# A change to a kernel

A Trainium2 kernel in Tile. Each change is traced through the code before it is run; then its result is given, and at the end why.

## The inputs

From the reference program:

~~~python
D_MODEL = 2048
BATCH = 1
SEQ = 512
DEPTH = 1
H_A = 8
DQK_A = 128
DV_A = 256
D_A = H_A * DV_A
QK_A = H_A * DQK_A
CHUNK = 64
CONV_K = 4
H_B = 16
D_NOPE = 128
D_ROPE = 64
D_HQK = D_NOPE + D_ROPE
D_VB = 128
D_B = H_B * D_VB
Q_LORA = 512
KV_LORA = 512
Q_BLOCK = 128
ROPE_THETA = 10000.0
EPS = 1e-6
NEG_INF = -1e30
SPLIT_SIZES = (QK_A, QK_A, D_A, D_A, H_A, H_A, D_A, Q_LORA, KV_LORA, D_ROPE, D_B, D_MODEL, D_MODEL)
N_IN = sum(SPLIT_SIZES)
kernel_name = "hybrid_mlstm_mla_gated_block"
_drawn_inputs = setup_inputs
def setup_inputs(seed: int = 0) -> dict:
    key = jax.random.key(seed)
    ks = jax.random.split(key, 16)
    f32 = jnp.float32
    def nrm(k, shape, scale):
        return jax.random.normal(k, shape, f32) * scale
    x = nrm(ks[0], (BATCH, SEQ, D_MODEL), 1.0)
    positions = (jax.random.randint(ks[1], (BATCH, 1), 0, 1024, dtype=jnp.int32)
                 + jnp.arange(SEQ, dtype=jnp.int32)[None, :])
    norm_g = 1.0 + nrm(ks[2], (DEPTH, D_MODEL), 0.02)
    w_in = nrm(ks[3], (DEPTH, D_MODEL, N_IN), D_MODEL ** -0.5)
    kb1, kb2 = jax.random.split(ks[4])
    gate_bias = jnp.concatenate([nrm(kb1, (DEPTH, H_A), 0.1),
                                 jnp.linspace(3.0, 6.0, H_A, dtype=f32)[None, :] + nrm(kb2, (DEPTH, H_A), 0.1)], axis=-1)
    conv_w = nrm(ks[5], (DEPTH, CONV_K, 2 * QK_A), CONV_K ** -0.5)
    mlstm_norm_g = 1.0 + nrm(ks[6], (DEPTH, D_A), 0.02)
    w_a = nrm(ks[7], (DEPTH, D_A, D_MODEL), D_A ** -0.5)
    q_lat_g = 1.0 + nrm(ks[8], (DEPTH, Q_LORA), 0.02)
    kv_lat_g = 1.0 + nrm(ks[9], (DEPTH, KV_LORA), 0.02)
    w_uq = nrm(ks[10], (DEPTH, Q_LORA, H_B * D_HQK), Q_LORA ** -0.5)
    w_ukv = nrm(ks[11], (DEPTH, KV_LORA, H_B * (D_NOPE + D_VB)), KV_LORA ** -0.5)
    q_norm_g = 1.0 + nrm(ks[12], (DEPTH, D_HQK), 0.02)
    k_norm_g = 1.0 + nrm(ks[13], (DEPTH, D_HQK), 0.02)
    w_b = nrm(ks[14], (DEPTH, D_B, D_MODEL), D_B ** -0.5)
    w_out = nrm(ks[15], (DEPTH, D_MODEL, D_MODEL), D_MODEL ** -0.5)
    return {"x": x, "positions": positions, "norm_g": norm_g, "w_in": w_in, "gate_bias": gate_bias,
            "conv_w": conv_w, "mlstm_norm_g": mlstm_norm_g, "w_a": w_a, "q_lat_g": q_lat_g,
            "kv_lat_g": kv_lat_g, "w_uq": w_uq, "w_ukv": w_ukv, "q_norm_g": q_norm_g,
            "k_norm_g": k_norm_g, "w_b": w_b, "w_out": w_out}
def setup_inputs(seed=0):
    import zlib
    import numpy as np
    out = dict(_drawn_inputs(seed))
    spreads = {}
    factors = {'norm_g': 7.557,
     'mlstm_norm_g': 8.0,
     'q_lat_g': 8.0,
     'kv_lat_g': 8.0,
     'q_norm_g': 8.0,
     'k_norm_g': 8.0}
    for name, (base, spread) in spreads.items():
        noise = np.random.default_rng([zlib.crc32(name.encode()), seed]).standard_normal(out[name].shape)
        drawn = base * np.exp(spread * noise) if base else spread * noise
        out[name] = __import__('jax').numpy.asarray(drawn.astype(out[name].dtype))
    for name, factor in factors.items():
        out[name] = (out[name] * factor).astype(out[name].dtype)
    return out
~~~

## The kernel

This version passes the check below. Parts that the changes do not touch are left out, as marked.

~~~python
# ... lines 1 to 6 stand in the diff
from concourse import mybir
from concourse._compat import with_exitstack
F32 = mybir.dt.float32
F32R = mybir.dt.float32r
BF16 = mybir.dt.bfloat16
I32 = mybir.dt.int32
AF = mybir.ActivationFunctionType
ALU = mybir.AluOpType
AX = mybir.AxisListType
P = 128
S = 512
T = S // P
D = 2048
KD = D // P
EPS = 1e-6
MASKED = -1e30
H_A, DK_A, DV_A = 8, 128, 256
H_B, DN, DR, DVB = 16, 128, 64, 128
DHQ = DN + DR
LORA = 512
KL = LORA // P
OFF_QA, OFF_KA, OFF_VA, OFF_OA, OFF_IF, OFF_ZA = 0, 1024, 2048, 4096, 6144, 6160
# ... lines 29 to 35 stand in the diff
    ctx: ExitStack,
    tc: tile.TileContext,
    x, positions, norm_g, w_in, gate_bias, conv_w, mlstm_norm_g, w_a,
    q_lat_g, kv_lat_g, w_uq, w_ukv, q_norm_g, k_norm_g, w_b, w_out,
    ident_c, tri_c, mask_c, freq_c,
    out,
):
    nc = tc.nc
    V, A, G, PE, SP = nc.vector, nc.scalar, nc.gpsimd, nc.tensor, nc.sync
    cst = ctx.enter_context(tc.tile_pool(name="cst", bufs=1))
    sp = ctx.enter_context(tc.tile_pool(name="sp", bufs=4))
    tp = ctx.enter_context(tc.tile_pool(name="tp", bufs=NB_T))
    pa = ctx.enter_context(tc.tile_pool(name="pa", bufs=NB_ACC, space=bass.MemoryType.PSUM))
    pb = ctx.enter_context(tc.tile_pool(name="pb", bufs=NB_AUX, space=bass.MemoryType.PSUM))
    dp = ctx.enter_context(tc.tile_pool(name="dp", bufs=1, space=bass.MemoryType.DRAM))
    cst.tile([P, 168], F32, tag="pad", name="pad")
    pools = {}
    def open_pool(name, side="left"):
        guard = tc.tile_pool(name=name, bufs=1, side=side, reuse_waits="tile")
        pools[name] = (guard, guard.__enter__())
        return pools[name][1]
    def close_pool(name):
        pools.pop(name)[0].__exit__(None, None, None)
    uid = [0]
    def nm(s):
        uid[0] += 1
        return f"{s}_{uid[0]}"
# ... lines 63 to 65 left out
    def big(shape, dt, name):
        p, n = big_pool[name in EARLY and len(big_pool) > 1]
        return p.tile(shape, dt, tag="big", name=nm(name), bufs=n)
    def tmp(n, name, dt=F32):
        return tp.tile([P, 516], dt, tag="tmp", name=nm(name))[:, :n]
    def small(shape, name, bufs=None):
        return sp.tile(shape, F32, tag=name, name=nm(name), bufs=bufs)
    def acc():
        return pa.tile([P, 512], F32, tag="acc", name=nm("acc"))
    def aux():
        return pb.tile([P, 512], F32, tag="aux", name=nm("aux"))
    def f32(ap):
        return ap.bitcast(F32)
    def split(dst_hi, dst_lo, src):
        hi = A.copy(dst_hi, src)
        lo = V.tensor_tensor(dst_lo, src, f32(dst_hi), ALU.subtract)
        return hi, lo
    def split_scaled(dst_hi, dst_lo, src, scale):
        A.activation(dst_hi, src, AF.Copy, scale=scale)
        V.scalar_tensor_tensor(dst_lo, src, scale, f32(dst_hi), ALU.mult, ALU.subtract)
    def mm3(ps, lh, ll, rh, rl, start, stop):
        PE.matmul(ps, lh, rh, start=start, stop=False)
        PE.matmul(ps, lh, rl, start=False, stop=False)
        PE.matmul(ps, ll, rh, start=False, stop=stop)
# ... lines 90 to 104 left out
    def behind_weights():
        return tc.issue_after(low[0].ins)
    def load_w(src, col, width, kn, first=0):
        per = max(1, 512 // width)
        hi = lo = None
        for i in range(kn):
            k = (i + first) % kn
            if k % per == 0:
                wp = wpool[0]
                raw = wp.tile([P, per, width], F32, tag="raw", name=nm("raw"), bufs=NB_RAW)
                loads[0] = SP.dma_start(
                    raw,
                    src[k * P:(k + per) * P, col:col + width].rearrange("(r p) c -> p r c", p=P),
                )
                hi = wp.tile([P, per, width], F32R, tag="whi", name=nm("whi"), bufs=NB_W)
                lo = wp.tile([P, per, width], F32R, tag="wlo", name=nm("wlo"), bufs=NB_L)
                with ExitStack() as held:
                    if hold[0]:
                        hold[0] -= 1
                        behind_parts(held)
                    low[0] = split(hi, lo, raw)[1]
            yield hi[:, k % per, :], lo[:, k % per, :]
    later = []
# ... lines 128 to 130 left out
    def proj_tok(weights, width, lhs, kn, evac):
        ps = [acc() for _ in range(T)]
        for k, (wh, wl) in enumerate(weights):
            lh, ll = lhs(k)
            for t in range(T):
                mm3(ps[t][:, :width], lh[:, t * P:(t + 1) * P], ll[:, t * P:(t + 1) * P], wh, wl,
                    k == 0, k == kn - 1)
            run_later()
            if k < kn - 1:
                yield T * 3 * width
        for t in range(T):
            evac(t, ps[t][:, :width])
        yield T * 3 * width
    def proj_ch(weights, nsub, rhs, kn, evac):
        ps = [acc() for _ in range(nsub)]
        for k, (wh, wl) in enumerate(weights):
            rh, rl = rhs(k)
            for s in range(nsub):
                mm3(ps[s], wh[:, s * P:(s + 1) * P], wl[:, s * P:(s + 1) * P], rh, rl,
                    k == 0, k == kn - 1)
            run_later()
            if k < kn - 1:
                yield nsub * 3 * S
        for s in range(nsub):
            evac(s, ps[s])
        yield nsub * 3 * S
    def drain(gen):
        for _ in gen:
            pass
    def weave(main, filler):
        for want in main:
            while want > 0:
                got = next(filler, None)
                if got is None:
                    break
                want -= got
    sap = open_pool("sap")
    h8p = open_pool("h8p", "right")
# ... lines 169 to 182 left out
    H8 = KD // 2
    hN, a11, sh, sl, whole = {}, [], [], [], {}
    def make_h(k):
        xr = x_in.pop(k)
        ps = aux()
        for t in range(T):
            PE.transpose(ps[:, t * P:(t + 1) * P], xr[:, t, :], ident)
        hi = hp.tile([P, S], F32R, tag=f"hh{k}", name=nm("hh"))
        lo = hp.tile([P, S], F32R, tag=f"hl{k}", name=nm("hl"))
# ... lines 192 to 213 left out
    def evac_c(g):
        def evac(t, ps):
            q, kv = cq_d[t // 2][:, t % 2, :], ckv_d[t // 2][:, t % 2, :]
            cc = tmp(368, "cc")
            copy = A.copy(cc, ps)
            if g == 2:
                copies.append(copy)
            if g == 0:
                A.dma_start(q[:, 0:368], cc)
            elif g == 1:
                A.dma_start(q[:, 368:512], cc[:, 0:144])
                A.dma_start(kv[:, 0:224], cc[:, 144:368])
            else:
                A.dma_start(kv[:, 224:512], cc[:, 0:288])
                V.tensor_copy(misc[:, t, :], ps[:, 288:368])
        return evac
    def load_c(col, gates):
        wp, n = wpool[0], 352 if gates else 368
        for k in range(KD):
            raw = wp.tile([P, 384], F32, tag="raw", name=nm("raw"), bufs=NB_RAW - 1)
            loads[0] = SP.dma_start(raw[:, :n], w_in[k * P:(k + 1) * P, col:col + n])
            hi = wp.tile([P, 384], F32R, tag="whi", name=nm("whi"), bufs=NB_W)
            lo = wp.tile([P, 384], F32R, tag="wlo", name=nm("wlo"), bufs=NB_L)
# ... lines 237 to 240 left out
    drain(proj_tok(load_c(OFF_C, False), 368, get_h, KD, evac_c(0)))
# ... lines 242 to 252 left out
        ps = aux()
# ... lines 254 to 259 left out
    def build(j):
# ... lines 261 to 264 left out
        def parts():
# ... lines 266 to 270 left out
            hi = h8p.tile([P, S], F32R, tag=f"h8h{j}", name=nm("h8h"))
            lo = h8p.tile([P, S], F32R, tag=f"h8l{j}", name=nm("h8l"))
# ... lines 273 to 283 left out
        def split_sums():
            for spill in spills:
                SP.dma_start(*spill)
            hi = sap.tile([P, 4, 256], F32R, tag=f"sh{j}", name=nm("sh"))
            lo = sap.tile([P, 4, 256], F32R, tag=f"sl{j}", name=nm("sl"))
# ... lines 289 to 308 left out
    cw = const([P, KD, 4], F32, "cw")
# ... lines 310 to 324 left out
    ] + [(cw[:, :, j], conv_w[0, j, :].rearrange("(k p) -> p k", p=P)) for j in range(4)]
    for _ in proj_tok(load_c(OFF_C + 368, False), 368, get_h, KD, evac_c(1)):
        with tc.issue_after(loads[0].ins):
            for _ in range(2):
                if small_loads:
                    SP.dma_start(*small_loads.pop(0))
    G.tensor_scalar(mgh, mgh, 0.5, None, ALU.mult)
    latT = [[], []]
    def latent(i, src, gain):
        c = [big([P, 2, 512], F32, "c") for _ in range(2)]
        for n in range(2):
            SP.dma_start(c[n], src[n])
        yield
        for k in range(KL):
            ps = aux()
            for t in range(T):
                PE.transpose(ps[:, t * P:(t + 1) * P], c[t // 2][:, t % 2, k * P:(k + 1) * P], ident)
            lt = big([P, 2, S], F32R, "lat")
            split_scaled(lt[:, 0, :], lt[:, 1, :], ps, gain[:, k:k + 1])
            latT[i].append((lt[:, 0, :], lt[:, 1, :]))
            yield 2000
    drain(proj_tok(load_c(OFF_C + 736, True), 368, get_h, KD, evac_c(2)))
    close_pool("wpc")
    close_pool("hp")
    v_d = [[dp.tile([P, T, 512], F32, tag=f"v{n}{i}", name=f"v{n}{i}") for n in "hl"] for i in range(4)]
    o_d, z_d, ga_g, gb_g = [
        [dp.tile([P, T, 512], F32, tag=f"{n}{i}", name=f"{n}{i}") for i in range(4)] for n in ("od", "zd", "gga", "ggb")]
    def tanh_out(dst):
        def done(t, src, inner):
            o = src if inner else tmp(512, "ot")
            A.activation(o, src, AF.Tanh, scale=0.5)
            A.dma_start(dst[:, t, :], o)
        return done
    def silu_out(dst):
        def done(t, src, inner):
            o = tmp(512, "ot")
            A.activation(o, src, AF.Tanh, scale=0.5)
# ... lines 362 to 367 stand in the diff
            split(hi, lo, src)
            A.dma_start(dst[0][:, t, :], f32(hi))
            A.dma_start(dst[1][:, t, :], f32(lo))
        return done
    def strassen(jobs, comb):
        count = [0]
        def load(src, row, col, ring):
            if ring:
                q = count[0] % NB_RING
                count[0] += 1
                raw = st["rra" if q < NB_RING - 1 else "rrb"].tile([P, 2, 512], F32, tag=f"rr{q}", name=nm("rr"))
            else:
                raw = st["rx"].tile([P, 2, 512], F32, tag="rx", name=nm("rx"), bufs=NB_X)
            SP.dma_start(raw, src[row:row + 256, col:col + 512].rearrange("(r p) c -> p r c", p=P))
            return raw
        half = H8 * P
        def prep(c, p, j):
            src, col = c["src"], c["col"]
            x, ring = c["x"], c["ring"]
            row = j * 256
            def minus(dst, a, b):
                V.tensor_tensor(dst, a, b, ALU.subtract)
            if p == 0:
                x[j] = load(src, row, col, False)
            elif p == 1:
                ring[0, j] = load(src, row, col + 512, True)
                minus(x[j], ring[0, j], x[j])
            elif p == 2:
                ring[1, j] = load(src, half + row, col + 512, True)
                minus(x[j], ring[1, j], x[j])
            elif p == 4:
                minus(ring[1, j], ring[1, j], ring[0, j])
            elif p == 5:
                ring[2, j] = load(src, half + row, col, True)
            elif p == 6:
                minus(x[j], x[j], ring[2, j])
        def part(c, p, j):
            w = c["ring"][1 if p in (3, 4) else 2, j] if p in (3, 4, 5) else c["x"][j]
            hi = st["wh"].tile([P, 2, 512], F32R, tag="sthi", name=nm("wh"), bufs=NB_HI)
            lo = st["wl"].tile([P, 2, 512], F32R, tag="stlo", name=nm("wl"), bufs=NB_LO)
            marks[:] = split(hi, lo, w)
            c["w"] = c.get("w", []) + [(hi, lo)]
        def mult(c, p, j):
            ps = c["ps"]
            if j == 0:
                if p == 0:
                    ps["a"] = [acc(), acc()]
                elif p == 1:
                    ps["c"] = [acc(), acc()]
                elif p in (2, 6):
                    ps["b"] = [aux(), aux()]
                elif p == 4:
                    ps["d"] = [acc(), aux()]
            out = ps["acbcdab"[p]]
            hi, lo = c["w"].pop(0)
# ... lines 423 to 429 stand in the diff
                    PE.matmul(out[i], lh[:, tok], hi[:, n, :], start=first, stop=False, skip_group_check=cont)
                    PE.matmul(out[i], lh[:, tok], lo[:, n, :], start=False, stop=False, skip_group_check=cont)
                    PE.matmul(out[i], ll[:, tok], hi[:, n, :], start=False, stop=k == H8 - 1, skip_group_check=cont)
        def finish(c, p):
            ps, outs = c["ps"], c["outs"]
            def keep(name, src):
                c[name] = st["s15"].tile([P, 2, 512], F32, tag=name, name=nm(name))
                later.extend(lambda i=i: A.copy(c[name][:, i, :], src[i]) for i in range(2))
            def summed(i, t, n, a, b, op):
                o = tmp(512, "co")
                V.tensor_tensor(o, a, b, op)
                outs[n](t, o, True)
            if p == 0:
                keep("s1", ps["a"])
            elif p == 1:
                keep("s5", ps["c"])
            elif p in (2, 4):
                u, src = c["s1"], ps["b" if p == 2 else "d"]
                later.extend(lambda i=i: V.tensor_tensor(u[:, i, :], src[i], u[:, i, :], ALU.add) for i in range(2))
                if p == 4:
                    later.extend(lambda i=i: summed(i, 2 + i, 1, c["s5"][:, i, :], u[:, i, :], ALU.add) for i in range(2))
            elif p == 3:
                later.extend(lambda i=i: summed(i, i, 1, ps["c"][i], c["s1"][:, i, :], ALU.add) for i in range(2))
            elif p == 5:
                later.extend(lambda i=i: outs[0](i, ps["a"][i], False) for i in range(2))
# ... lines 455 to 462 stand in the diff
        part(*steps[0])
        for i in copies:
            tc.add_manual_dep(i.ins, marks[0].ins.name, in_turn, reason="first weights before the copies")
        for n, s in enumerate(steps):
            if n + 2 < len(steps):
                prep(*steps[n + 2])
            if n + 1 < len(steps):
                part(*steps[n + 1])
            mult(*s)
            run_later()
            if s[2] == H8 // 2 - 1:
                finish(s[0], s[1])
            yield 12 * 512
    def comb_h(p, k):
        while len(a11 if p == 0 else sh) <= k:
            run_later()
        if p == 0:
            return a11[k][:, 0, :], a11[k][:, 1, :]
        if p in (5, 6):
            n = slice((p - 5) * 256, (p - 4) * 256)
            return tuple(x[:, n] for x in hN[H8 + k])
        n = {1: 0, 2: 1, 3: 3, 4: 2}[p]
        return sh[k][:, n, :], sl[k][:, n, :]
# ... lines 486 to 495 stand in the diff
    ssr = const([P, T], F32, "ssr")
    krope = const([P, T, DR], F32, "krope")
    def rope_setup():
        V.tensor_copy(pos_f, pos_i)
        jq, z2, sn, cs = [rB[:, a * P:(a + 1) * P] for a in range(4)]
        angf, cosf = [wg_raw.rearrange("p k c -> p (k c)")[:, a * P:(a + 1) * P] for a in range(2)]
# ... lines 502 to 510 left out
        rest = math.pi / 2
        parts = []
        for _ in range(4):
            m, e = math.frexp(rest)
            part = math.floor(m * 64) / 64 * 2.0 ** e
            parts.append(part)
            rest -= part
        parts.append(rest)
        for part in parts:
            V.scalar_tensor_tensor(angf, jq, -part, angf, ALU.mult, ALU.add)
# ... lines 521 to 532 left out
        V.tensor_scalar(cs, z2, CC[0], None, ALU.mult)
# ... lines 534 to 592 left out
    def normalised(src):
# ... lines 594 to 609 left out
        for _ in range(4):
            yield
        for t in range(T):
# ... lines 613 to 617 left out
            SP.dma_start(src[t // 2][:, t % 2, :], x)
    side = chain(rope_setup(), normalised(cq_d), normalised(ckv_d))
    lats = [latent(i, src, gain) for i, (src, gain) in enumerate(((cq_d, qlg), (ckv_d, kvlg)))]
    last = 28 * len(jobs) - 9
    for n, _ in enumerate(strassen(jobs, comb_h)):
        if n == last:
            close_pool("sap")
            wpool[0] = open_pool("wp")
            big_pool.extend((None, (open_pool("bpa"), NB_A)))
            for lat in lats:
                next(lat)
        elif n >= 28:
            with ExitStack() as held:
                behind_parts(held)
                next(side, None)
    assert next(side, None) is None
    hold[0] = 3
    while later:
        run_later()
    for n in reversed(STP):
        close_pool(n)
    big_pool[0] = (open_pool("bpb"), NB_B)
    htp = open_pool("htp", "right")
    for k in range(H8):
        ht = htp.tile([P, 2, S], F32R, tag=f"ht{k}", name=nm("ht"))
        SP.dma_start(f32(ht), htop_d[k])
        hN[k] = (ht[:, 0, :], ht[:, 1, :])
    def load_h(col):
        return load_w(w_in, col, 256, KD, first=H8)
    def get_n(k):
        return hN[(k + H8) % KD]
# ... lines 649 to 654 stand in the diff
        def evac_q(t, ps):
            pv = ps.rearrange("p (u f) -> p u f", u=2)
            A.copy(qn[:, t], pv[:, :, 0:DN])
            V.tensor_copy(qr[:, t], pv[:, :, DN:DHQ])
            for u in range(2):
                A.activation(junk[:, :DHQ], pv[:, u, :], AF.Square, accum_out=ss[:, 0, t, u:u + 1])
        yield from proj_tok(load_w(w_uq, p * 384, 384, KL), 384, lambda k: latT[0][k], KL, evac_q)
        kn = big([P, T, 2, DN], F32, "kn")
        vh = big([P, T, 2, DVB], F32R, "vh")
        vl = big([P, T, 2, DVB], F32R, "vl")
        def evac_kv(t, ps):
            pv = ps.rearrange("p (u w f) -> p u w f", u=2, w=2)
            V.tensor_copy(kn[:, t], pv[:, :, 0, :])
            split(vh[:, t], vl[:, t], pv[:, :, 1, :])
            for u in range(2):
                A.activation(junk[:, :DN], pv[:, u, 0, :], AF.Square, accum_out=ss[:, 1, t, u:u + 1])
        yield from proj_tok(load_w(w_ukv, p * 512, 512, KL), 512, lambda k: latT[1][k], KL, evac_kv)
        ms = small([P, 2, T, 2], "ms")
        V.tensor_tensor(ss[:, 1], ss[:, 1], ssr.unsqueeze(2).broadcast_to([P, T, 2]), ALU.add)
        V.tensor_scalar(ms, ss, 1.0 / DHQ, EPS, ALU.mult, ALU.add)
        rs = small([P, 2, T, 2], "rs")
        rsqrt(rs.rearrange("p a t u -> p (a t u)"), ms.rearrange("p a t u -> p (a t u)"), 16)
        srq = small([P, T, 2], "srq")
        G.tensor_scalar(srq, rs[:, 0], DHQ ** -0.5, None, ALU.mult)
        qro = tmp(512, "qro").rearrange("p (t u f) -> p t u f", t=T, u=2)
        qrt = tmp(512, "qrt").rearrange("p (t u f) -> p t u f", t=T, u=2)
        def ub(tab):
            return tab.unsqueeze(2).broadcast_to([P, T, 2, tab.shape[-1]])
        G.tensor_tensor(qro, qr, ub(rqa), ALU.mult)
        G.tensor_tensor(qrt[:, :, :, 0:32], qr[:, :, :, 32:64], ub(rqb[:, :, 0:32]), ALU.mult)
        G.tensor_tensor(qrt[:, :, :, 32:64], qr[:, :, :, 0:32], ub(rqb[:, :, 32:64]), ALU.mult)
        G.tensor_tensor(qro, qro, qrt, ALU.add)
        krs = tmp(512, "krs").rearrange("p (t u f) -> p t u f", t=T, u=2)
# ... lines 688 to 700 stand in the diff
        ps = {}
        for name in ("qro", "krs"):
            ps[name] = aux()
            for t in range(T):
                PE.transpose(ps[name][:, t * P:(t + 1) * P], c[name][:, t].rearrange("p u f -> p (u f)"), ident)
        q = c["qst"] = big([P, 2, S], F32R, "qst")
        hi = c["krh"] = big([P, 2, S], F32R, "krh")
        lo = c["krl"] = big([P, 2, S], F32R, "krl")
        for u in range(2):
            own, other = halves(u)
            G.memset(f32(lo[other, u, :]), 0.0)
            split(q[own, u, :], q[other, u, :], ps["qro"][own])
            split(hi[own, u, :], lo[own, u, :], ps["krs"][own])
            G.tensor_copy(hi[other, u, :], f32(hi[own, u, :]))
    def transposed(src, scale, name):
        ps = aux()
        for t in range(T):
            PE.transpose(ps[:, t * P:(t + 1) * P], src(t), ident)
        o = big([P, 2, S], F32R, name)
        if scale is None:
            split(o[:, 0, :], o[:, 1, :], ps)
        else:
            split_scaled(o[:, 0, :], o[:, 1, :], ps, scale)
        return o
    def scores(c, u, i):
        h = c[u]
        n = max(256, (i + 1) * P)
        ib = slice(i * P, (i + 1) * P)
        qnT, knT, qst, krh, krl = h["qnT"], h["knT"], c["qst"], c["krh"], c["krl"]
        ps = aux()
        mm3(ps[:, :n], qnT[:, 0, ib], qnT[:, 1, ib], knT[:, 0, :n], knT[:, 1, :n], True, False)
        PE.matmul(ps[:, :n], qst[:, u, ib], krh[:, u, :n], start=False, stop=False)
        PE.matmul(ps[:, :n], qst[:, u, ib], krl[:, u, :n], start=False, stop=True)
# ... lines 734 to 744 left out
    def probs_t(c, u, i):
# ... lines 746 to 753 left out
        ps = aux()
        for j in range(i + 1):
            PE.transpose(ps[:, j * P:(j + 1) * P], pr[:, j * P:(j + 1) * P], ident)
        pv = ps.rearrange("p (j i) -> p j i", i=P)
        na = min(2, i + 1)
        split(pt_a[0][:, 0:na, ib], pt_a[1][:, 0:na, ib], pv[:, 0:na, :])
        if i >= 2:
            nb = i - 1
            ob = slice(i * P - 256, i * P - 256 + P)
            split(pt_b[:, 0, 0:nb, ob], pt_b[:, 1, 0:nb, ob], pv[:, 2:2 + nb, :])
    def values(p, c, u):
# ... lines 765 to 774 left out
        go = tmp(512, "go")
        V.tensor_tensor(go, po, c["gz"][:, u, :], ALU.mult)
        SP.dma_start(gb_d[p][:, u, :], go)
    def pair_attn(p, c):
        for u in range(2):
            c[u] = dict(
                qnT=transposed(lambda t: c["qn"][:, t, u, :], gqn[:, 0:1], "qnT"),
                knT=transposed(lambda t: c["kn"][:, t, u, :], gkn[:, 0:1], "knT"),
            )
            if u == 0:
                rope_operands(c)
        yield KEYS_AHEAD
        for step in ("S00 S01", "X00 S02", "X01 S03", "X02 S10", "X03 S11", "O0 X10 S12", "X11 S13", "X12", "X13", "O1"):
            for w in step.split():
                u = int(w[1])
                if w[0] == "S":
                    scores(c, u, int(w[2]))
# ... lines 792 to 798 stand in the diff
    G.memset(f32(nT), 0.0)
    pick = const([P, 8], F32R, "pick")
    G.memset(f32(pick), 0.0)
    G.tensor_copy(pick[0:8, :], ident[0:8, 0:8])
    G.tensor_copy(pick[32:40, :], ident[32:40, 32:40])
    emm = const([P, T, 8], F32, "emm")
    ab = const([P, T, T, 8], F32, "ab")
    def mlstm_gates():
        gt = small([P, T, 16], "gt", bufs=1)
# ... lines 808 to 810 left out
        e = small([P, T, 8], "lg_e", bufs=1)
        V.scalar_tensor_tensor(e, fp, -1.0, fp, ALU.mult, ALU.max)
        A.activation(e, e, AF.Exp, scale=-1.0)
        zq = small([P, T, 8], "lg_z", bufs=1)
# ... lines 815 to 817 left out
        wq = small([P, T, 8], "lg_w", bufs=1)
# ... lines 819 to 827 left out
        lfT = tmp(512, "lfT")[:8, :]
        iT = tmp(512, "iT")[:8, :]
        mT = tmp(512, "mT")[:8, :]
        ps = aux()
        ps2 = aux()
        for t in range(T):
            PE.transpose(ps[:8, t * P:(t + 1) * P], lf[:, t, :], ident)
            PE.transpose(ps2[:8, t * P:(t + 1) * P], gt[:, t, 0:8], ident)
# ... lines 836 to 839 left out
        ps = aux()
        for t in range(T):
            PE.matmul(ps[:8, t * P:(t + 1) * P], lf[:, t, :], tri, start=True, stop=True)
        V.tensor_tensor(iT, mT, ps[:8, :], ALU.subtract)
        split(nT[0:8, :], nT[32:40, :], iT)
        yield 4000
        ps = aux()
        lff = lf.rearrange("p t h -> p (t h)")
        PE.matmul(ps[:, 0:32], tri, lff, start=True, stop=True)
        PE.matmul(ps[:, 32:64], ones, lff, start=True, stop=True)
        for t in range(T):
            PE.transpose(ps[:, 64 + 8 * t:72 + 8 * t], mT[:, t * P:(t + 1) * P], ident[:8, :8])
        gs = const([P, T, 8], F32, "gs")
        V.tensor_copy(gs.rearrange("p t h -> p (t h)"), ps[:, 32:64])
        A.activation(emm.rearrange("p t h -> p (t h)"), ps[:, 64:96], AF.Exp, scale=-1.0)
        for j in range(T):
# ... lines 856 to 907 stand in the diff
        G.memset(f32(vh[:, :, 256:257]), 1.0)
        G.memset(f32(vh[:, :, 257:258]), 0.0)
        SP.dma_start(f32(vh[:, :, 0:256]), v_d[h // 2][0][:, :, cols])
        yield
        vl = c["vl"] = big([P, T, 288], F32R, "vl")
        G.memset(f32(vl[:, :, 256:258]), 0.0)
        SP.dma_start(f32(vl[:, :, 0:256]), v_d[h // 2][1][:, :, cols])
        yield
        to = big([P, T, 256], F32, "to")
        SP.dma_start(to, o_d[h // 2][:, :, cols])
        yield
        og = c["og"] = big([P, T, 256], F32, "og")
        SP.dma_start(og, z_d[h // 2][:, :, cols])
        yield
        yield
        yield
        with behind_weights():
            V.scalar_tensor_tensor(og, to, 1.0, og, ALU.add, ALU.mult)
    def head_mlstm(h, c):
        qT, kT, vh, vl = (c[n] for n in ("qT", "kT", "vh", "vl"))
        pn = aux()
        PE.matmul(pn, pick[:, h:h + 1].broadcast_to([P, P]), nT, start=True, stop=True)
        wd_a = big([P, 2, S], F32, "wda")
        wd_b = big([P, 2, 256], F32, "wdb")
        pt_a = [big([P, 2, S], F32R, "sta") for _ in range(2)]
        pt_b = big([P, 2, 2, 256], F32R, "stb")
        def dst(j):
# ... lines 935 to 938 left out
        for j in range(T):
            wd, sh, sl = dst(j)
            n = S - j * P
            V.tensor_scalar(wd[:, 0:P], pn[:, j * P:(j + 1) * P], ab[:, j, j, h:h + 1], None, ALU.max)
            for i in range(j, T):
                o = (i - j) * P
                A.activation(wd[:, o:o + P], wd[:, 0:P] if i == j else pn[:, i * P:(i + 1) * P], AF.Exp,
# ... lines 946 to 952 left out
            split(sh, sl, wd)
            yield MLSTM_STEP
        num = big([P, T, 288], F32, "num")
        ss = small([P, T], "ssn")
        for i in range(T):
            ps = aux()
            for j in range(i + 1):
                _, sh, sl = dst(j)
                o = slice((i - j) * P, (i - j + 1) * P)
                mm3(ps[:, :258], sh[:, o], sl[:, o], vh[:, j, 0:258], vl[:, j, 0:258], j == 0, j == i)
            A.copy(num[:, i, 0:258], ps[:, :258])
            A.activation(junk[:, :256], ps[:, :256], AF.Square, accum_out=ss[:, i:i + 1])
            yield MLSTM_STEP
# ... lines 966 to 977 left out
    def head_scale(h, c):
        num, rs, og = (c[n] for n in ("num", "rs", "og"))
        with behind_weights():
            for t in range(T):
                V.scalar_tensor_tensor(og[:, t, :], num[:, t, 0:256], rs[:, t:t + 1], og[:, t, :], ALU.mult, ALU.mult)
    def head_out(h, c):
        for s in range(2):
            ps = aux()
            for t in range(T):
                PE.transpose(ps[:, t * P:(t + 1) * P], c["og"][:, t, s * P:(s + 1) * P], ident)
            go = tmp(512, "go")
# ... lines 989 to 1076 stand in the diff
    def transpose_y(k):
        ps = aux()
        for t in range(T):
            PE.transpose(ps[:, t * P:(t + 1) * P], u_t[k // 4][:, t, (k % 4) * P:(k % 4 + 1) * P], ident)
        y = gp.tile([P, 2, S], F32R, tag="g", name=nm("y"), bufs=16)
        split(y[:, 0, :], y[:, 1, :], ps)
        yT[k] = (y[:, 0, :], y[:, 1, :])
    for d in range(4):
        th = g2p.tile([P, T, 512], F32, tag="gate", name=nm("gate"), bufs=1)
        SP.dma_start(th, ga_g[d])
        def evac_a(t, ps, th=th, u=u_t[d]):
            V.scalar_tensor_tensor(th[:, t, :], th[:, t, :], 1.0, ps, ALU.add, ALU.mult)
            V.tensor_tensor(u[:, t, :], u[:, t, :], th[:, t, :], ALU.add)
        drain(proj_tok(load_w(w_a, d * 512, 512, KD), 512, get_ga, KD, evac_a))
        later.extend(lambda k=k: transpose_y(k) for k in range(4 * d, 4 * d + 4))
    def get_y(k):
        while k not in yT:
            run_later()
        return yT[k]
    for c0, width in ((0, 512), (512, 512), (1024, 512), (1536, 256), (1792, 256)):
        nb = slice(c0, c0 + width)
        def evac_out(t, ps, nb=nb):
            xo = tmp(nb.stop - nb.start, "xo")
            SP.dma_start(xo, x[0, t * P:(t + 1) * P, nb])
            V.scalar_tensor_tensor(xo, ps, 0.25, xo, ALU.mult, ALU.add)
            SP.dma_start(out[0, t * P:(t + 1) * P, nb], xo)
        drain(proj_tok(load_w(w_out, c0, width, KD), width, get_y, KD, evac_out))
    for name in ("g2p", "wp", "up", "gp"):
        close_pool(name)
_INS = ["x", "positions", "norm_g", "w_in", "gate_bias", "conv_w", "mlstm_norm_g", "w_a",
        "q_lat_g", "kv_lat_g", "w_uq", "w_ukv", "q_norm_g", "k_norm_g", "w_b", "w_out"]
_STACKED = {"w_in", "w_a", "w_uq", "w_ukv", "w_b", "w_out"}
# ... lines 1109 to 1118 left out
def kernel(**inputs):
# ... lines 1120 to 1129 left out
    for name, a in arrays.items():
        args.append(nc.dram_tensor(name, a.shape, mybir.dt.from_np(a.dtype), kind="ExternalInput").ap())
    args.append(nc.dram_tensor("out_0", (1, S, D), F32, kind="ExternalOutput").ap())
# ... lines 1133 to 1136 left out
~~~

## The check

Each version is built for the chip and then run in the instruction-level simulator with its race detector on. The run must end, and the outputs must be finite and agree with the reference within bounds. A version can fail by a data race, a semaphore race, a deadlock, NaN or inf, wrong values, a read of memory that it has not written, or a refusal by the build. The simulator fills memory that was never written with NaN and refuses most reads of bytes that still belong to an earlier tile. Tile gives a tile its slot at its first write; tiles of one tag take their slots in the order in which the code first writes them, while other ready work may be reordered; a deadlock over slots is found when the kernel is built. The race detector takes semaphore waits and drains, with what follows from them, as order. Queue order serves between TensorE's matmuls and transposes, except in the row-tile case below; on another engine it does not order a compute instruction's write after an earlier compute instruction's read, whatever the distance. It also counts as data races, when nothing orders them, two engines on one PSUM bank and 32-partition quadrant, reads included; two matmuls from different row tiles of one tiling mode into one bank and quadrant; and two Pool instructions in which different Q7 cores both read or both write the same 16 partitions, the cores being counted from each operand's start partition. A wait on an engine's compute instruction covers its earlier compute instructions. Most reads of SBUF or PSUM bytes last written under another tensor's name are refused, padding included.

## Change 1, to the kernel above

~~~diff
--- before.py
+++ after.py
@@ -1,6 +1,6 @@
 import math
 from contextlib import ExitStack
-from itertools import chain
+from itertools import chain, islice
 import numpy as np
 import concourse.bass as bass
 import concourse.tile as tile
@@ -29,7 +29,7 @@
 OFF_C, OFF_ZB, OFF_GA, OFF_GB = 8208, 9296, 11344, 13392
 NB_RAW, NB_W, NB_L, NB_A, NB_B, NB_HEAD, NB_T, NB_ACC, NB_AUX = 4, 3, 2, 15, 12, 17, 6, 5, 3
 NB_X, NB_RING, NB_HI, NB_LO = 5, 8, 3, 2
-KEYS_AHEAD, ATTN_STEP, MLSTM_STEP, OUT_AHEAD, G_AHEAD, CONV_WAIT = 8000, 7800, 6000, 10000, 6, 8
+KEYS_AHEAD, ATTN_STEP, MLSTM_STEP, OUT_AHEAD, G_AHEAD = 8000, 7800, 4500, 8000, 6
 EARLY = {"lat", "c", "gz", "vh", "vl", "rope", "rk"}
 @with_exitstack
 def hybrid_kernel(
@@ -362,6 +362,14 @@
             V.scalar_tensor_tensor(o, o, 1.0, src, ALU.add, ALU.mult)
             A.dma_start(dst[:, t, :], o)
         return done
+    def silu_out_ch(dst):
+        def done(t, src, inner):
+            o = tmp(512, "ot")
+            A.activation(o, src, AF.Tanh, scale=0.5)
+            V.scalar_tensor_tensor(o, o, 1.0, src, ALU.add, ALU.mult)
+            n = (t // 2) * 256
+            A.dma_start(dst[t % 2][:, :, n:n + 256], o.rearrange("p (s c) -> p s c", s=2))
+        return done
     def split_out(dst):
         def done(t, src, inner):
             hi, lo = tmp(512, "oh", F32R), tmp(512, "ol", F32R)
@@ -423,7 +431,13 @@
             for n in range(2):
                 k = 2 * j + n
                 lh, ll = comb(p, k)
-                for i in range(2):
+                for i in range(4 if c["ch"] else 0):
+                    o, ch = out[i // 2][:, (i % 2) * 256:(i % 2 + 1) * 256], slice(i * P, (i + 1) * P)
+                    first = k == 0 and p not in (3, 5) and i % 2 == 0
+                    PE.matmul(o, hi[:, n, ch], lh, start=first, stop=False, skip_group_check=True)
+                    PE.matmul(o, hi[:, n, ch], ll, start=False, stop=False, skip_group_check=True)
+                    PE.matmul(o, lo[:, n, ch], lh, start=False, stop=k == H8 - 1, skip_group_check=True)
+                for i in range(0 if c["ch"] else 2):
                     tok = slice(i * P, (i + 1) * P)
                     first = k == 0 and p not in (3, 5)
                     cont = p in (3, 5)
@@ -455,8 +469,8 @@
             else:
                 later.extend(lambda i=i: summed(i, 2 + i, 0, c["s1"][:, i, :], ps["b"][i], ALU.subtract) for i in range(2))
         steps = []
-        for src, col, outs in jobs:
-            c = dict(src=src, col=col, outs=outs, x={}, ring={}, ps={})
+        for src, col, outs, ch in jobs:
+            c = dict(src=src, col=col, outs=outs, ch=ch, x={}, ring={}, ps={})
             steps += [(c, p, j) for p in range(7) for j in range(H8 // 2)]
         prep(*steps[0])
         prep(*steps[1])
@@ -486,10 +500,12 @@
     STP = ("rra", "rx", "wl", "wh", "rrb", "s15")
     st = {n: open_pool(n, "right") for n in STP}
     jobs = []
+    gz_d = [dp.tile([P, 2, S], F32, tag=f"gz{p}", name=f"gz{p}") for p in range(8)]
+    gz_pairs = [gz_d[2 * i:2 * i + 2] for i in range(4)]
     for off, dst, kind in ((OFF_OA, o_d, tanh_out), (OFF_ZA, z_d, silu_out), (OFF_GA, ga_g, tanh_out),
-                           (OFF_GB, gb_g, tanh_out), (OFF_VA, v_d, split_out)):
+                           (OFF_GB, gb_g, tanh_out), (OFF_ZB, gz_pairs, silu_out_ch), (OFF_VA, v_d, split_out)):
         for i in range(2):
-            jobs.append((w_in, off + 1024 * i, [kind(dst[2 * i]), kind(dst[2 * i + 1])]))
+            jobs.append((w_in, off + 1024 * i, [kind(dst[2 * i]), kind(dst[2 * i + 1])], off == OFF_ZB))
     pos_f = const([P, T], F32, "pos_f")
     rq = const([P, 2, T, DR], F32, "rq")
     rqa, rqb = rq[:, 0], rq[:, 1]
@@ -649,6 +665,8 @@
     gb_d = [dp.tile([P, 2, S], F32, tag=f"gb{p}", name=f"gb{p}") for p in range(8)]
     ga_d = [dp.tile([P, 2, S], F32, tag=f"ga{p}", name=f"ga{p}") for p in range(8)]
     def pair_proj(p, c):
+        c["gz"] = big([P, 2, S], F32, "gz")
+        SP.dma_start(c["gz"], gz_d[p])
         qn = big([P, T, 2, DN], F32, "qn")
         qr = tmp(512, "qr").rearrange("p (t u f) -> p t u f", t=T, u=2)
         ss = small([P, 2, T, 2], "ss")
@@ -688,13 +706,14 @@
         G.tensor_tensor(krs, ub(krope), rs[:, 1].unsqueeze(3).broadcast_to([P, T, 2, DR]), ALU.mult)
         G.tensor_tensor(kn, kn, rs[:, 1].unsqueeze(3).broadcast_to([P, T, 2, DN]), ALU.mult)
         c.update(qn=qn, kn=kn, vh=vh, vl=vl, qro=qro, krs=krs, srq=srq)
-    def pair_gate(p, c):
-        gz = c["gz"] = big([P, 2, S], F32, "gz")
+    qk_d = [dp.tile([P, 2, S], F32, tag=f"qk{h}", name=f"qk{h}") for h in range(H_A)]
+    def block_qk(n):
+        p, odd = divmod(n, 2)
         def evac(s, ps):
-            th = tmp(512, "th")
-            A.activation(th, ps, AF.Tanh, scale=0.5)
-            V.scalar_tensor_tensor(gz[:, s, :], th, 1.0, ps, ALU.add, ALU.mult)
-        yield from proj_ch(load_h(OFF_ZB + p * 256), 2, get_n, KD, evac)
+            x = tmp(512, "xq")
+            A.copy(x, ps)
+            A.dma_start(qk_d[2 * p + s][:, odd, :], x)
+        yield from proj_ch(load_h((OFF_KA if odd else OFF_QA) + p * 256), 2, get_n, KD, evac)
     def halves(u):
         return slice(u * 64, u * 64 + 64), slice(64 - u * 64, 128 - u * 64)
     def rope_operands(c):
@@ -792,7 +811,6 @@
                 elif w[0] == "X":
                     probs_t(c, u, int(w[2]))
                 else:
-                    drain(gates[p] or ())
                     values(p, c, u)
             yield ATTN_STEP
     nT = const([P, S], F32R, "nT")
@@ -856,52 +874,105 @@
             V.tensor_tensor(ab[:, j, j, :], ip[:, j, :], ps[:, 8 * j:8 * j + 8], ALU.subtract)
             for i in range(j + 1, T):
                 V.tensor_tensor(ab[:, j, i, :], ab[:, j, i - 1, :], gs[:, i - 1, :], ALU.add)
+    def reload(src, pool, dst):
+        g = []
+        def fetch():
+            p, n = divmod(len(g), 2)
+            g.append(pool.tile([P, 2, S], F32R, tag="g", name=nm("g"), bufs=16))
+            SP.dma_start(f32(g[-1][:, 1, :]), src[p][:, n, :])
+        for _ in range(G_AHEAD):
+            fetch()
+        yield
+        for k in range(KD):
+            if len(g) < KD:
+                fetch()
+            split(g[k][:, 0, :], g[k][:, 1, :], f32(g[k][:, 1, :]))
+            dst.append((g[k][:, 0, :], g[k][:, 1, :]))
+            yield
+    def lazily(g, rest):
+        def get(k):
+            while k + 1 >= len(g) and len(g) < KD:
+                next(rest)
+            return g[k]
+        return get
+    u_t = []
+    def out_b(d):
+        def evac(t, ps):
+            u = u_t[d]
+            V.scalar_tensor_tensor(u[:, t, :], u[:, t, :], 1.0, ps, ALU.add, ALU.mult)
+        for k, want in enumerate(proj_tok(load_w(w_b, d * 512, 512, KD), 512, get_gb, KD, evac)):
+            if k == H8:
+                u_t.append(pools["up"][1].tile([P, T, 512], F32, tag=f"u{d}", name=f"u{d}"))
+                SP.dma_start(u_t[d], gb_g[d])
+            yield want
     cs = [dict() for _ in range(8)]
-    first = pair_gate(0, cs[0])
-    weave(chain(*lats), first)
-    drain(first)
+    blocks = [block_qk(n) for n in range(8)]
+    weave(chain(*lats), blocks[0])
+    drain(blocks[0])
     drain(pair_proj(0, cs[0]))
-    second = pair_gate(1, cs[1])
-    weave(mlstm_gates(), second)
-    drain(second)
-    gates = [None, None] + [pair_gate(p, cs[p]) for p in range(2, 8)]
-    for p in range(8):
-        proj = pair_proj(p + 1, cs[p + 1]) if p < 7 else iter(())
-        weave(pair_attn(p, cs[p]), chain(gates[p] or (), proj, *gates[max(2, p + 1):p + 3]))
-        drain(proj)
+    weave(mlstm_gates(), blocks[1])
+    drain(blocks[1])
+    del blocks[:2]
+    begun = []
+    def ahead(only_begun=False):
+        while blocks and (begun or not only_begun):
+            begun[:] = [True]
+            for want in blocks[0]:
+                yield want
+            del blocks[0], begun[:]
+    for p in range(7):
+        proj = pair_proj(p + 1, cs[p + 1])
+        first = chain(ahead(True), proj)
+        weave(pair_attn(p, cs[p]), chain(first, ahead()))
+        drain(first)
         cs[p] = None
+    drain(ahead())
+    close_pool("htp")
+    close_pool("h8p")
+    gp = open_pool("gp", "right")
+    gB = []
+    rest = reload(gb_d, gp, gB)
+    next(rest)
+    get_gb = lazily(gB, rest)
+    filler = chain(*(out_b(d) for d in range(4)))
+    weave(pair_attn(7, cs[7]), islice(filler, 7))
     close_pool("bpb")
     close_pool("bpa")
     big_pool[:] = [(open_pool("bph"), NB_HEAD)]
-    def conv_qk(p, base, blk, res, wait):
-        def evac(s, ps):
-            k = blk + 2 * p + s
+    open_pool("up", "right")
+    def head_conv(h, c):
+        xs, parts = [], []
+        for n in range(2):
             xp = tmp(516, "xp")
             G.memset(xp[:, 0:3], 0.0)
-            A.copy(xp[:, 3:515], ps)
+            SP.dma_start(xp[:, 3:515], qk_d[h][:, n, :])
+            xs.append(xp)
+        def conv(n):
+            xp, k = xs[n], 8 * n + h
             o = big([P, 2, S], F32R, "qkT")
-            b = []
+            c["kT" if n else "qT"] = o
+            b = tmp(512, "cv")
             def taps(j0, j1):
                 for j in range(j0, j1):
-                    V.scalar_tensor_tensor(b[0], xp[:, j:j + S], cw[:, k, j:j + 1], b[0], ALU.mult, ALU.add)
-            def first():
-                b.extend((tmp(512, "cv"), tmp(512, "th")))
-                with behind_weights():
-                    V.tensor_scalar(b[0], xp[:, 3:515], cw[:, k, 3:4], None, ALU.mult)
-                    taps(0, 1)
-            def second():
-                taps(1, 3)
-                A.activation(b[1], b[0], AF.Tanh, scale=0.5)
-            def third():
-                V.scalar_tensor_tensor(b[0], b[1], 1.0, b[0], ALU.add, ALU.mult)
-                A.copy(o[:, 0, :], b[0])
-            def fourth():
-                V.tensor_tensor(o[:, 1, :], b[0], f32(o[:, 0, :]), ALU.subtract)
-            if s == 0:
-                later.extend([lambda: None] * wait)
-            later.extend((first, second, third, fourth))
-            res.append(o)
-        yield from proj_ch(load_h(base + p * 256), 2, get_n, KD, evac)
+                    V.scalar_tensor_tensor(b, xp[:, j:j + S], cw[:, k, j:j + 1], b, ALU.mult, ALU.add)
+            with behind_weights():
+                V.tensor_scalar(b, xp[:, 3:515], cw[:, k, 3:4], None, ALU.mult)
+                taps(0, 1)
+            yield
+            taps(1, 3)
+            th = xp[:, 0:512]
+            A.activation(th, b, AF.Tanh, scale=0.5)
+            yield
+            V.scalar_tensor_tensor(b, th, 1.0, b, ALU.add, ALU.mult)
+            A.copy(o[:, 0, :], b)
+            yield
+            V.tensor_tensor(o[:, 1, :], b, f32(o[:, 0, :]), ALU.subtract)
+            yield
+        q, k = conv(0), conv(1)
+        for turn in ((), (), (), (q,), (q, k), (q, k), (q, k), (k,)):
+            for part in turn:
+                next(part)
+            yield
     def head_load(h, c):
         cols = slice((h % 2) * 256, (h % 2 + 1) * 256)
         vh = c["vh"] = big([P, T, 288], F32R, "vh")
@@ -989,88 +1060,37 @@
             A.activation(go, ps, AF.Copy, scale=mgh[:, 2 * h + s:2 * h + s + 1])
             SP.dma_start(ga_d[h][:, s, :], go)
         hs[h] = None
-    def block_qk(n, wait=CONV_WAIT):
-        p, res = n // 2, []
-        yield from conv_qk(p, *((OFF_KA, 8) if n % 2 else (OFF_QA, 0)), res, wait)
-        for u in range(2):
-            hs[2 * p + u]["kT" if n % 2 else "qT"] = res[u]
     hs = [dict() for _ in range(H_A)]
-    for n in range(3):
-        drain(block_qk(n, 0))
-    drain(head_load(0, hs[0]))
-    def reload(src, pool, dst):
-        g = []
-        def fetch():
-            p, n = divmod(len(g), 2)
-            g.append(pool.tile([P, 2, S], F32R, tag="g", name=nm("g"), bufs=16))
-            SP.dma_start(f32(g[-1][:, 1, :]), src[p][:, n, :])
-        for _ in range(G_AHEAD):
-            fetch()
-        yield
-        for k in range(KD):
-            if len(g) < KD:
-                fetch()
-            split(g[k][:, 0, :], g[k][:, 1, :], f32(g[k][:, 1, :]))
-            dst.append((g[k][:, 0, :], g[k][:, 1, :]))
-            yield
-    def lazily(g, rest):
-        def get(k):
-            while k + 1 >= len(g) and len(g) < KD:
-                next(rest)
-            return g[k]
-        return get
-    u_t = []
-    def out_b(d):
-        u = up.tile([P, T, 512], F32, tag=f"u{d}", name=f"u{d}")
-        SP.dma_start(u, gb_g[d])
-        u_t.append(u)
-        def evac(t, ps):
-            V.scalar_tensor_tensor(u[:, t, :], u[:, t, :], 1.0, ps, ALU.add, ALU.mult)
-        yield from proj_tok(load_w(w_b, d * 512, 512, KD), 512, get_gb, KD, evac)
     def heads():
         for h in range(H_A):
-            ahead = head_load(h + 1, hs[h + 1]) if h + 1 < H_A else iter(())
+            conv = ahead = iter(())
+            if h + 1 < H_A:
+                conv, ahead = head_conv(h + 1, hs[h + 1]), head_load(h + 1, hs[h + 1])
             for n, want in enumerate(head_mlstm(h, hs[h])):
+                next(conv, None)
                 next(ahead, None)
                 if h and n == 4:
                     head_scale(h - 1, hs[h - 1])
                 if h and n == 6:
                     head_out(h - 1, hs[h - 1])
                 yield want
+            drain(conv)
             drain(ahead)
-            yield None
         for _ in range(2):
             yield OUT_AHEAD
         head_scale(H_A - 1, hs[H_A - 1])
         for _ in range(2):
             yield OUT_AHEAD
         head_out(H_A - 1, hs[H_A - 1])
-    filler = block_qk(3)
-    done = 0
-    for want in heads():
-        if want is not None:
-            weave([want], filler)
-            continue
-        done += 1
-        if done < 5:
-            drain(filler)
-            filler = block_qk(done + 3, CONV_WAIT if done < 4 else 0)
-        elif done == 5:
-            drain(filler)
-            close_pool("htp")
-            close_pool("h8p")
-            gp = open_pool("gp", "right")
-            up = open_pool("up", "right")
-            gB = []
-            rest = reload(gb_d, gp, gB)
-            next(rest)
-            get_gb = lazily(gB, rest)
-            filler = chain(out_b(0), out_b(1))
-    drain(filler)
+    start = head_conv(0, hs[0])
+    for load in head_load(0, hs[0]):
+        next(start)
+        next(filler)
+    drain(start)
+    weave(heads(), filler)
     close_pool("bph")
     g2p = open_pool("g2p")
-    for d in range(2, 4):
-        drain(out_b(d))
+    drain(filler)
     gA = []
     get_ga = lazily(gA, reload(ga_d, g2p, gA))
     yT = {}
~~~

### Trace

1. Hunks in order.
 - `islice` is imported. `CONV_WAIT` is dropped, `MLSTM_STEP` becomes 4500 and `OUT_AHEAD` 8000.
 - `silu_out_ch` is new: a tmp tile and a DMA into the `gz` DRAM tiles.
 - `mult` gains a channel-major branch: four 256-column outputs in two PSUM banks.
 - Jobs carry `ch`; two ZB jobs are added, and `gz_d`.
 - `pair_proj` loads `gz` into the `big` tag. `pair_gate` becomes `block_qk`, writing `qk_d`. The gate drain goes.
 - `reload`, `lazily` and `out_b` move up; `u_t` is now allocated at `k == H8`.
 - The attention loop uses `blocks`/`begun`/`ahead`. `gp` opens before pair 7.
 - `head_conv` replaces `conv_qk`. `heads` and its driver are rewritten.

2. Channel-major product. `o = out[i // 2][:, (i % 2) * 256:...]`, stationary `hi[:, n, ch]` [128,128], moving `lh`, which the token branch slices as two 128-token pieces, so 256 tokens. For i=0 and 1 the output is bank 0, columns 0:256 and 256:512; for i=2 and 3, bank 1. Does the missing start at i=1 accumulate stale data? At k=0, i=0 starts, and the Trainium skill's PSUM page says `first_mm` clears the bits of the whole 2 KiB bank on the written quadrants. So i=1 finds clear bits and overwrites, then adds. No second start comes to that bank to clear i=0's bits. For p=3 and p=5 nothing starts, and the sums continue on `c` and `a`, whose bits p=1 and p=0 set. All writes are full K=128 matmuls, so row tiles do not differ.

3. Does the layout reach `gz_d` correctly? Bank index i now means a pair of 128-channel blocks, and `t = 2*tokenhalf + i`. `dst[t % 2]` picks the pair and `(t // 2) * 256` the tokens. Job i, output n gives channels 1024i + 512n + 256(t%2), which is `gz_d[4i+2n+t%2]`. The last case, i=1, n=1, t=3, is `gz_d[7][:, :, 256:512]`, columns ending at 9296+2048 = 11344 = OFF_GA. The source is [128,2,256] after the rearrange. The value is (tanh(x/2)+1)·x, as the removed `pair_gate` computed. The Strassen combinations are elementwise over a bank, so transposing the layout does not disturb them.

4. Job count 12: `last = 28*12-9 = 327`, local step 19 of the last job, p=4 j=3. `sap` closes after the last use of `sh`; p=5 and 6 read `hN`. `side` has more steps than before, so its assertion is not endangered.

5. `gz` slots. `gz` is EARLY, so it goes to `bpa` with 15 slots. `lat` holds 8; gz, vh and vl of two pairs hold 6: 14. For pair 0, 4 c + 8 lat + 3 is 15, and the c tiles die before pair 1. In `bpb`, qnT, knT twice, qst, krh, krl, three probability tiles and next qn, kn give 12 of 12. That early start of the projection is what pair 0 already had in the passing version. The allocation lines for the probability tiles are left out; their use shows three.

6. `begun` logic. When `weave` stops inside `ahead()`, that generator is discarded, but `blocks[0]` stays in the list and `begun` is true. The next pair's `ahead(True)` resumes that block, deletes it, clears `begun` and stops; then `proj` runs. If `weave` stops inside `first`, `drain(first)` completes it. So two `load_w` streams never interleave, and a suspended block's 2 acc tiles are released before the projection takes 4 of 5. `drain(ahead())` empties the rest before `htp` closes.

7. `gb_d[7]` is the dangerous one: is it fetched before pair 7 writes it? `next(rest)` fetches 6. `get(k)` runs `rest` until len(g) ≥ k+2, each step fetching one more. `islice(filler, 7)` allows k=0..6. `get(6)` needs 8 steps: 14 fetches, indices 0..13, so `gb_d[0]` to `gb_d[6]`, all written by then. Index 14, `gb_d[7]`, needs `get(7)`, the eighth advance, after `pair_attn(7)` is fully issued. `islice` consumes nothing beyond seven.

8. `up`: `u_t` is allocated at k==8 of `out_b(0)`. The first seven yields are k=0..6, and the start loop supplies k=7 onwards after `open_pool("up")`. Its evac comes at k=15, so `u_t[0]` exists and is loaded.

9. Space. `gp` is 16×4096 = 65536; `htp` + `h8p` released 32768+32768 = 65536. In the head phase `bph` is 17×4608 = 78336 (the 288-wide tiles), `up` 4×8192 = 32768: 111104. The attention phase had 27×4096 = 110592, so this is 512 bytes more. Over the common pools: gp 65536 + 111104 + wp (4+3+2)×2048 = 18432, in all 195072. The Strassen phase: h8p 32768, ring 32768, rx 20480, weights 20480, s15 8192, sh/sl 65536, total 180224, plus `a11` at 8×2048 = 16384 (its allocation is left out, its bytes must live somewhere), 196608. That already passing peak is higher, by 1536 bytes. The passing version also kept `up` open beside `bph`. Growth is covered.

10. `head_conv`. `qk_d[2p+s][:, odd, :]` is head 2p+s; `k = 8*n + h` equals the old `blk + 2p + s`. Columns 0:3 are memset and 3:515 loaded; taps j=0,1,2 and the j=3 read of `xp[:, 3:515]` read up to 514, so column 515 is never read. `th = xp[:, 0:512]` overwrites the input after the last tap in program order, across engines, and Tile tracks that write after read. q advances in turns 3..6 and k in 4..7, four yields each, so no bare `next` runs out. `head_load` gives six yields in the start loop, under `start`'s eight.

11. Slots in `tmp` (6): two xp and two cv are 4, with go making 5. In `bph` (17): at n=2, 5 inputs + 5 work + previous og, num + vh', vl', to' is 15. At n=3 qT, kT, wda and wdb have had their last uses, so qT' and og' give 13. `behind_weights` edges point only at earlier Vector splits; with these counts slot waits also point backwards, so no cycle forms.

12. `y` tiles in `gp` come after `drain(filler)`, when all gB reads are issued. `drain(filler)` after `bph` closes does not touch `bph`. `heads` no longer yields None, which `weave` could not take.

13. No fault stands. The riskiest new access is the early reading of `gb_d` during pair 7, closed by `islice(filler, 7)` with 14 fetches; next is the shared-bank start flag, closed by `i % 2 == 0`. The remaining doubt is in unseen lines on `tmp` and `big` use. The forecast is that the version passes.

Verdict before the run: it passes the check (chance of passing: 84 in 100).

### Result

The version passed the check. It also gave the right result on a Trainium2 chip.

## Why change 1 passed

A near version deadlocked:

~~~text
DeadlockException: Deadlock detected!
Tile acc_1805_10605 (needed by I-10621, InstMatmult from kernel.py::87) is waiting for a slot of tag 'acc' of pool 'pa' (bufs=5); all of that tag's slots are held by acc_1772_10474, acc_1773_10475, acc_1802_10602, acc_1803_10603, acc_1804_10604.
Tile whi_1824_10692 (needed by I-10694, InstTensorCopy from kernel.py::80) is waiting for a slot of tag 'whi' of pool 'wp' (bufs=3); all of that tag's slots are held by whi_1807_10608, whi_1810_10626, whi_1821_10674.
[cut]
~~~

From that version to this one:

~~~diff
--- before.py
+++ after.py
@@ -913,11 +913,19 @@
     weave(mlstm_gates(), blocks[1])
     drain(blocks[1])
-    ahead = chain(*blocks[2:])
+    del blocks[:2]
+    begun = []
+    def ahead(only_begun=False):
+        while blocks and (begun or not only_begun):
+            begun[:] = [True]
+            for want in blocks[0]:
+                yield want
+            del blocks[0], begun[:]
     for p in range(7):
         proj = pair_proj(p + 1, cs[p + 1])
-        weave(pair_attn(p, cs[p]), chain(proj, ahead))
-        drain(proj)
+        first = chain(ahead(True), proj)
+        weave(pair_attn(p, cs[p]), chain(first, ahead()))
+        drain(first)
         cs[p] = None
-    drain(ahead)
+    drain(ahead())
     close_pool("htp")
     close_pool("h8p")
~~~

The easiest place to break was an unfinished `block_qk` carried from one pair into the next. `weave` can stop inside it, while its `proj_ch` holds two `acc` tiles and keeps loading weights. `pair_proj` then runs `proj_tok`, which takes `[acc() for _ in range(T)]`, four tiles. The tag has five, and 2 + 4 = 6.

The near version issued `chain(proj, ahead)`, so the projection came before the rest of the block. Its message fits: `acc_1805_10605` waits while five tiles hold the tag. `acc_1802` to `acc_1805` are numbered consecutively, as the four tiles of one `proj_tok` are, and `acc_1772` and `acc_1773` are the pair of the block begun before it. The block's release needs its later matmuls, whose weights come after the projection's in the order of the `whi` tag. `whi_1824_10692` waits too: the three `whi` tiles that hold the slots are all numbered after `acc_1805`, so they are the projection's own weights, and their last matmuls stand behind the one that waits for `acc_1805`.

This version runs `first = chain(ahead(True), proj)`. `begun` stays true while a block is open, so `ahead(True)` finishes exactly that block, evacuates its banks, clears `begun` and stops. The projection then meets five free slots. `blocks[0]` stays in the list when the outer generator is dropped, so no part is lost. The rule, that a tile waits until its tag has a free slot, comes from the message; the counts come from the code.

The trace in hindsight. The forecast was right. Step 6 decided it: it followed `begun` through a stop inside `ahead()` and set two held `acc` tiles against four of five, the collision of the near version's message. Step 7 also recounts: 6 + 8 = 14 fetches, indices 0 to 13, before `gb_d[7]` is written.

Step 5's probability tiles, step 9's `a11` bytes and step 11's head-phase tmp count rested on left-out lines; the pass settles that these slots and bytes fit. The right result on the chip settles the shared-bank start in step 2 and the `gz_d` layout in step 3.

To carry over. When a filler generator that holds PSUM tiles can be suspended and another projection is issued before it resumes, add both projections' tiles against the tag's `bufs`, and check that the begun one is finished first.
